# A change to a kernel

A Trainium2 kernel in raw Bass. Each change is traced through the code before it is run; then its result is given, and at the end why.

## The inputs

From the reference program:

~~~python
D_MODEL = 1024
BATCH = 1
SEQ = 256
DEPTH = 2
N_HEADS_ATTN = 8
HEAD_DIM = 64
N_KV_GROUPS = 2
HEADS_PER_GROUP = N_HEADS_ATTN // N_KV_GROUPS
D_ATTN = N_HEADS_ATTN * HEAD_DIM
D_KV = N_KV_GROUPS * HEAD_DIM
D_CONV = D_MODEL - D_ATTN
CONV_WIDTH = 3
CMP_BLOCK = 32
CMP_STRIDE = 16
CMP_OVERLAP = CMP_BLOCK // CMP_STRIDE
CMP_HIDDEN = 256
SEL_BLOCK = 64
SEL_RATIO = SEL_BLOCK // CMP_STRIDE
N_SELECT = 16
WINDOW = 512
Q_BLOCK = 128
ROPE_THETA = 500000.0
ROPE_DIM = HEAD_DIM // 4
D_FF = 2816
N_GATES = 3 * N_HEADS_ATTN
D_IN_PROJ = D_ATTN + 6 * D_KV + N_GATES + 3 * D_CONV
EPS = 1e-6
NEG_INF = -1e30
FORCE_SCORE = 1e9
MAX_POS_OFFSET = 1024
SCALE = 1.0 / math.sqrt(HEAD_DIM)
DEPTH_2 = 1
GRID_W = 64
CTX_LEN = 256
N_MOD = 6
F_GROUPS = 8
F_GROUP_DIM = 128
F_WIDTH = F_GROUPS * F_GROUP_DIM
D_INNER = 2 * D_MODEL
N_HEADS = D_INNER // HEAD_DIM
N_GROUPS = 4
HEADS_PER_GROUP_2 = N_HEADS // N_GROUPS
D_STATE = 128
BC_WIDTH = N_GROUPS * D_STATE
CONV_K = 5
CHUNK = 128
def setup_inputs(seed=0):
    out = dict(first_inputs(seed))
    for name, value in second_inputs(seed + 1).items():
        if name != "x":
            out[name + "_2"] = value
    return out
def setup_inputs(seed=0):
    import zlib
    import numpy as np
    out = dict(_drawn_inputs(seed))
    spreads = {}
    factors = {'cmp_pe_k': 8.0,
     'cmp_pe_v': 3.398,
     'ctx_2': 8.0,
     'c_ctx_2': 6.061,
     'b_mod_2': 3.707,
     'norm1_w_2': 7.136,
     'norm2_w_2': 3.548,
     'conv_b_2': 8.0,
     'd_skip_2': 64.0,
     'ssd_norm_w_2': 8.0,
     'b_router_2': 8.0,
     'b_gate_up_2': 8.0,
     'b_down_2': 42.027}
    for name, (base, spread) in spreads.items():
        noise = np.random.default_rng([zlib.crc32(name.encode()), seed]).standard_normal(out[name].shape)
        drawn = base * np.exp(spread * noise) if base else spread * noise
        out[name] = __import__('jax').numpy.asarray(drawn.astype(out[name].dtype))
    for name, factor in factors.items():
        out[name] = (out[name] * factor).astype(out[name].dtype)
    return out
~~~

## The kernel

This version passes the check below. Parts that the changes do not touch are left out, as marked.

~~~python
import numpy as np
import concourse.bass as bass
from concourse import mybir
F32 = mybir.dt.float32
F32R = mybir.dt.float32r
I32 = mybir.dt.int32
U32 = mybir.dt.uint32
ALU = mybir.AluOpType
ACT = mybir.ActivationFunctionType
AX = mybir.AxisListType
P = 128
SEQ = 256
MT = SEQ // P
D = 1024
KD = D // P
# ... lines 16 to 40 left out
N_EXP, TOP_K = 32, 4
N_MOD = 6
SLOTS = 64
ROUNDS = SEQ // SLOTS
SHARED = {name: sem for sem, names in {
# ... lines 46 to 48 left out
    "second_dve": "mod_T tap dt xw_c xw h1 h_decayed decay yo y_sum y z_mul AB_even uT_lo y_lo hx_lo g0 gated mix mix_lo o_gained",
    "second_act": "conv_silu turn_out softplus d_exp h0 cbT dec_exp z_out z_silu gate AB_odd uT_hi y_hi hx_hi g_out mix_hi masks",
    "second_pe": "conv_mm conv_turned cumsum state_c cb seg state off diag z_mm four_t four_d g_spread y_turned mix_turned",
    "router_pe": "logits_T logits counts W_turned shift_mm",
    "router_act": "top_exp WT",
# ... lines 54 to 65 left out
    def up(self, name, *key):
        step = 16 if name.startswith("dma_") else 1
        sem = self.sem(name)
        count = self.n[SHARED.get(name, name)] = self.n[SHARED.get(name, name)] + step
        if key:
            assert (name, key) not in self.marks, (name, key)
            self.marks[name, key] = count
        return sem, step
    def at(self, name, *key, back=0):
        sem, n = self.sem(name), self.known.get((name, key), 1)
        return sem, self.value(name, n, back)
# ... lines 77 to 112 left out
def constants():
# ... lines 114 to 116 left out
    c["ident"] = np.eye(P)
# ... lines 118 to 148 left out
    at, off = {}, 0
    for k, v in c.items():
        at[k] = (off, v.shape[1])
        off += v.shape[1]
    return at, np.concatenate([v.astype(np.float32) for v in c.values()], axis=1)
# ... lines 154 to 175 left out
        self.before, self.turn = before, before.turn + 1 if before else 1
class Kernel:
    def __init__(self, nc, t, known):
# ... lines 179 to 183 left out
        self.bank = [nc.alloc_psum_tensor(f"bank{i}", [P, 512], F32) for i in range(8)]
# ... lines 185 to 198 left out
        self.ident = self.const("ident")
# ... lines 200 to 204 left out
        at = self.nc.sbuf_base
# ... lines 206 to 263 left out
        sp, at, up = self.nc.sync, self.s.at, self.s.up
# ... lines 265 to 276 left out
    def act_split(self, n=1):
        act, at, up = self.nc.scalar, self.s.at, self.s.up
        for half in self.halves[self.act_half:self.act_half + n]:
            if half.h == 0:
                act.wait_ge(*at("dma_first_half", 0))
            elif half.j == 0 or half.h == 1:
                act.wait_ge(*at(f"dma_ring{half.chunk.slot}", half.chunk.c))
            if half.h >= 2:
                act.wait_ge(*at("half_used", half.h - 2))
            hi = self.split[half.buf][0][:, 0:half.k * half.width]
            act.copy(hi, self.part(half)).then_inc(*up("half_hi", half.h))
            self.act_half += 1
    def dve_split(self, n=1):
        dve, at, up = self.nc.vector, self.s.at, self.s.up
        for half in self.halves[self.dve_half:self.dve_half + n]:
            hi, lo = (v[:, 0:half.k * half.width] for v in self.split[half.buf])
            dve.wait_ge(*at("half_hi", half.h))
            dve.tensor_tensor(lo, self.part(half), hi.bitcast(F32), ALU.subtract).then_inc(
                *(self.freed_up(half.chunk.c) if half.ends_chunk else up("half_lo", half.h)))
            self.dve_half += 1
# ... lines 297 to 314 left out
        pe, at, up = self.nc.tensor, self.s.at, self.s.up
# ... lines 316 to 330 left out
    def pe_deep(self, actT, kt, part_ready, first=None, between=None):
        pe, at, up = self.nc.tensor, self.s.at, self.s.up
        k0 = 0
        while k0 < kt:
            if between and k0 in between:
                between[k0]()
            half, w = self.pe_take()
            whole = k0 + half.k < kt or first is None
            for m0 in range(1 if whole else MT):
                for k in range(half.k):
                    if part_ready(k0 + k) and m0 == 0:
                        pe.wait_ge(*at(*part_ready(k0 + k)))
                    for m in (range(MT) if whole else (m0,)):
                        for h in range(2):
                            mm = self.matmul3(self.bank[2 * m + h][:, :], actT,
                                              (slice(None), k0 + k, slice(m * P, (m + 1) * P)),
                                              w, (slice(None), k, slice(h * 512, (h + 1) * 512)),
                                              k0 + k == 0, k0 + k == kt - 1)
                if not whole and m0 == 0:
                    mm.then_inc(*up("first_tile", first))
            k0 += half.k
            mm.then_inc(*up("half_used", half.h))
        return "half_used", half.h
    def act_rstd(self, st, src, width, col):
        act, at, up = self.nc.scalar, self.s.at, self.s.up
# ... lines 356 to 361 left out
        pool, at, up = self.nc.gpsimd, self.s.at, self.s.up
# ... lines 363 to 368 left out
        pool, at, up = self.nc.gpsimd, self.s.at, self.s.up
# ... lines 370 to 375 left out
        act, at, up = self.nc.scalar, self.s.at, self.s.up
# ... lines 377 to 380 left out
        dve, at, up = self.nc.vector, self.s.at, self.s.up
# ... lines 382 to 384 left out
    def pe_turn(self, st, src, kt, waits):
        pe, at, up = self.nc.tensor, self.s.at, self.s.up
        for w in waits:
            pe.wait_ge(*at(*w))
        for q in range(kt // 2):
# ... lines 390 to 392 left out
            for k in (0, 1):
                for m in range(MT):
                    tr = pe.transpose(self.bank[b][:, k * SEQ + m * P:k * SEQ + (m + 1) * P],
                                      src[:, m, (2 * q + k) * P:(2 * q + k + 1) * P], self.ident)
            tr.then_inc(*up("turned", st, q))
    def act_turn_hi(self, st, gain, dst, kt):
        act, at, up = self.nc.scalar, self.s.at, self.s.up
# ... lines 400 to 411 left out
        dve, at, up = self.nc.vector, self.s.at, self.s.up
# ... lines 413 to 427 left out
    def pe_turn_x(self, st):
        pe, at, up = self.nc.tensor, self.s.at, self.s.up
        for m in range(MT):
            for h in range(2):
                pe.wait_ge(*at(*self.x_done(m, h)))
                for k in range(4):
                    tr = pe.transpose(self.bank[4 + 2 * m + h][:, k * P:(k + 1) * P],
                                      self.x[:, m, (4 * h + k) * P:(4 * h + k + 1) * P], self.ident)
                tr.then_inc(*up("turned", st, m, h))
    def act_turn_x(self, st, gain):
        act, at, up = self.nc.scalar, self.s.at, self.s.up
# ... lines 439 to 446 left out
        self.act_split(1)
        self.act_rstd(st, self.x, D, 0)
    def dve_turn_x(self, st, gain):
        dve, at, up = self.nc.vector, self.s.at, self.s.up
        for h in range(2):
            if h:
                self.dve_split(1)
# ... lines 454 to 462 left out
        act, at, up = self.nc.scalar, self.s.at, self.s.up
# ... lines 464 to 471 left out
        pool, at, up = self.nc.gpsimd, self.s.at, self.s.up
# ... lines 473 to 479 left out
        dve, at, up = self.nc.vector, self.s.at, self.s.up
# ... lines 481 to 503 left out
        at = self.layer * N_LAYER_COLS + LAYER_COLS[name][0]
# ... lines 505 to 513 left out
    def pe_ffn(self, st):
        pe, at, up = self.nc.tensor, self.s.at, self.s.up
        self.pe_turn_x(st)
        def hidden_turned(i, width):
            pe.wait_ge(*at("hid", st, i, MT - 1))
            for j2 in range(0, width // P, 2):
# ... lines 520 to 523 left out
                for j in (0, 1):
                    for m in range(MT):
                        tr = pe.transpose(self.bank[b][:, j * SEQ + m * P:j * SEQ + (m + 1) * P],
                                          self.hid[i % 2][:, m, (j2 + j) * P:(j2 + j + 1) * P], self.ident)
                tr.then_inc(*up("hid_turned", st, q))
# ... lines 529 to 543 left out
        self.down_done = self.pe_deep(self.hT, KF, lambda k: None if k % 2 else ("hT_lo", st, k // 2), st, between)
    def act_ffn(self, st):
        act, at, up = self.nc.scalar, self.s.at, self.s.up
        if not self.before:
            self.act_split(1)
# ... lines 549 to 557 left out
        for i in range(N_GU + 1):
            width = 512 if i < N_GU else FF_TAIL
            self.act_split(4 if i < N_GU else 2)
# ... lines 561 to 570 left out
            if i == 1 and not self.before:
# ... lines 572 to 574 left out
                act.copy(self.causal_r[:, 0:P], self.ident)
# ... lines 576 to 581 left out
        if self.last_ffn:
            self.act_split(3)
            self.act_context_turned()
            self.act_split(KF // 2 - 5)
        else:
            self.act_split(KF // 2 - 1)
        self.act_add_normed(st, self.down_done, 0.5)
    def dve_ffn(self, st):
        dve, at, up = self.nc.vector, self.s.at, self.s.up
        if not self.before:
            self.dve_split(1)
# ... lines 593 to 604 left out
        for i in range(N_GU + 1):
            width = 512 if i < N_GU else FF_TAIL
            self.dve_split(4 if i < N_GU else 2)
# ... lines 608 to 623 left out
        if self.last_ffn:
            self.dve_split(3)
            self.dve_context_turned()
            self.dve_split(KF // 2 - 5)
        else:
            self.dve_split(KF // 2 - 1)
        self.dve_add_normed(st)
    def ffn(self, st, before, pre, post_row, last_ffn=False):
        self.ffn_views()
        self.st, self.last_ffn = st, last_ffn
        self.before, self.gain = before, self.gain_of(pre)
# ... lines 635 to 640 left out
        act, at, up = self.nc.scalar, self.s.at, self.s.up
# ... lines 642 to 653 left out
        dve, at, up, last = self.nc.vector, self.s.at, self.s.up, self.s.last
# ... lines 655 to 686 left out
        dve, up, last = self.nc.vector, self.s.up, self.s.last
# ... lines 688 to 697 left out
        at = [0]
# ... lines 699 to 721 left out
        at[0] = scratch
# ... lines 723 to 732 left out
        pool, at, up = self.nc.gpsimd, self.s.at, self.s.up
# ... lines 734 to 754 left out
    def pe_turned(self, srcs, b, name, *key):
        for i, src in enumerate(srcs):
            for m in range(MT):
                tr = self.nc.tensor.transpose(self.bank[b][:, i * SEQ + m * P:i * SEQ + (m + 1) * P], src(m), self.ident)
        tr.then_inc(*self.s.up(name, *key))
    def pe_scores(self, st, i):
        pe, at, up, bank = self.nc.tensor, self.s.at, self.s.up, self.bank
# ... lines 762 to 777 left out
    def pe_turn_p(self, st, i):
        pe, at, up, bank = self.nc.tensor, self.s.at, self.s.up, self.bank
        b, m, g = self.units[i]
        pe.wait_ge(*at("p", st, i))
        for half in range(2):
# ... lines 783 to 786 left out
            for hh in (2 * half, 2 * half + 1):
                for kb in range(m + 1):
                    tr = pe.transpose(bank[4 + half][:, ((hh % 2) * 2 + kb) * P:((hh % 2) * 2 + kb + 1) * P],
                                      self.sc[i % 2][:, hh, kb * P:(kb + 1) * P], self.ident)
            tr.then_inc(*up("p_turned", st, i, half))
    def pe_values(self, st, i):
        pe, at, up = self.nc.tensor, self.s.at, self.s.up
# ... lines 794 to 805 left out
        pe, at, up = self.nc.tensor, self.s.at, self.s.up
# ... lines 807 to 823 left out
    def pe_mixer(self, st):
        pe, at, up, bank, ident = self.nc.tensor, self.s.at, self.s.up, self.bank, self.ident
# ... lines 826 to 852 left out
        for i in range(8):
# ... lines 854 to 858 left out
            elif i == 2:
# ... lines 860 to 865 left out
            elif i == 1:
                self.pe_compressed_kv(st)
                self.pe_mod_turn(st, 0)
            elif i == 2:
                self.pe_compressed_scores(st)
            else:
                if i == 4:
                    self.pe_compressed_p(st)
                elif i > 4 and i < 7:
# ... lines 875 to 881 left out
    def pe_turn_part(self, st, src, b):
        pe, up = self.nc.tensor, self.s.up
        for q in range(2):
            for k in (0, 1):
                for m in range(MT):
                    tr = pe.transpose(self.bank[b + q][:, k * SEQ + m * P:k * SEQ + (m + 1) * P],
                                      src[:, m, (2 * q + k) * P:(2 * q + k + 1) * P], self.ident)
            tr.then_inc(*up("turned", st, q))
    def pe_turn_u(self, st):
        pe, at = self.nc.tensor, self.s.at
# ... lines 892 to 895 left out
        pe, at = self.nc.tensor, self.s.at
# ... lines 897 to 901 left out
        pe, at, up = self.nc.tensor, self.s.at, self.s.up
# ... lines 903 to 925 left out
        pe, at, up, bank = self.nc.tensor, self.s.at, self.s.up, self.bank
# ... lines 927 to 936 left out
    def pe_compressed_turn(self, st):
        pe, at, up = self.nc.tensor, self.s.at, self.s.up
        pe.wait_ge(*at("cmp_hid", st))
        pe.wait_ge(*at("mod_copied", self.mod_at))
        for hb in range(2):
            tr = pe.transpose(self.bank[7][:, hb * 64:(hb + 1) * 64], self.hid_c[0:64, hb * P:(hb + 1) * P],
                              self.ident[0:64, 0:64])
        tr.then_inc(*up("cmp_turned", st))
    def pe_compressed_kv(self, st):
        pe, at, up, bank = self.nc.tensor, self.s.at, self.s.up, self.bank
# ... lines 947 to 956 left out
        pe, at, up, bank = self.nc.tensor, self.s.at, self.s.up, self.bank
# ... lines 958 to 965 left out
    def pe_compressed_p(self, st):
        pe, at, up = self.nc.tensor, self.s.at, self.s.up
        pe.wait_ge(*at("mod_copied", self.mod_at + 2))
        pe.wait_ge(*at("cmp_p", st))
        for m in range(MT):
            tr = pe.transpose(self.bank[7][:, m * P:(m + 1) * P], self.s_c[:, m].rearrange("p a b n -> p (a b n)"),
                              self.ident)
        tr.then_inc(*up("cmp_p_turned", st))
    def pe_compressed_o(self, st, m):
        pe, at, up = self.nc.tensor, self.s.at, self.s.up
# ... lines 976 to 980 left out
        pe, at, up, bank = self.nc.tensor, self.s.at, self.s.up, self.bank
# ... lines 982 to 996 left out
    def pe_mod_turn(self, st, n):
        pe, at, up, bank = self.nc.tensor, self.s.at, self.s.up, self.bank
# ... lines 999 to 1002 left out
        elif n == 2:
            pe.wait_ge(*at("cmp_pT", st))
        elif n in (3, 4):
# ... lines 1006 to 1011 left out
        dve, at, up = self.nc.vector, self.s.at, self.s.up
# ... lines 1013 to 1017 left out
        dve, at, up = self.nc.vector, self.s.at, self.s.up
# ... lines 1019 to 1025 left out
        act, at, up = self.nc.scalar, self.s.at, self.s.up
# ... lines 1027 to 1039 left out
        act, up = self.nc.scalar, self.s.up
# ... lines 1041 to 1043 left out
        act, at = self.nc.scalar, self.s.at
# ... lines 1045 to 1050 left out
        act, at, up = self.nc.scalar, self.s.at, self.s.up
# ... lines 1052 to 1055 left out
    def act_mixer(self, st):
        act, at, up, bank = self.nc.scalar, self.s.at, self.s.up, self.bank
        z = self.z
        self.act_turn_x(st, self.col["mix_pre"])
        self.act_split(2)
        self.act_z(st, 0, z[:, :, 0:512])
        self.act_split(2)
        self.act_z(st, 1, z[:, :, 512:1024])
        self.act_qT(st, 0)
        self.act_split(2)
# ... lines 1066 to 1070 left out
        self.act_split(2)
# ... lines 1072 to 1086 left out
        for i in range(8):
# ... lines 1088 to 1095 left out
            if i == 0:
                self.act_split(2)
            elif i in (1, 2):
                act.wait_ge(*at(*self.bg_done[i - 1]))
                self.act_evac(st, 5, self.bg, i - 1, 7)
            elif i == 3:
# ... lines 1102 to 1104 left out
            elif i == 4:
                act.wait_ge(*at("cmp_p_turned", st))
                act.copy(flat(self.pcT), bank[7][:, 0:SEQ]).then_inc(*up("cmp_pT", st))
            elif i == 5:
                self.act_split(1)
            elif i == 6:
                self.act_split(1)
# ... lines 1112 to 1121 left out
        self.act_split(1)
        self.act_turn_half((st, "o"), 0)
        self.act_split(1)
        self.act_split(1)
        self.act_add_normed(st, self.out_done, 1.0)
    def act_turn_half(self, st, k0):
        act, at, up = self.nc.scalar, self.s.at, self.s.up
# ... lines 1129 to 1137 left out
        dve, at, up = self.nc.vector, self.s.at, self.s.up
# ... lines 1139 to 1147 left out
        dve, at, up = self.nc.vector, self.s.at, self.s.up
# ... lines 1149 to 1157 left out
        dve, at, up, last = self.nc.vector, self.s.at, self.s.up, self.s.last
# ... lines 1159 to 1176 left out
        dve, at, up = self.nc.vector, self.s.at, self.s.up
# ... lines 1178 to 1184 left out
    def dve_mixer(self, st):
        dve, at, up, last, bank = self.nc.vector, self.s.at, self.s.up, self.s.last, self.bank
        att, z = self.att, self.z
        self.dve_turn_x(st, self.col["mix_pre"])
        self.dve_split(2)
# ... lines 1190 to 1197 left out
        self.dve_split(2)
        self.dve_split(2)
# ... lines 1200 to 1207 left out
        self.dve_split(2)
# ... lines 1209 to 1229 left out
        for i in range(8):
# ... lines 1231 to 1246 left out
            if i == 0:
                self.dve_compressed_turn(st)
                self.dve_split(2)
            elif i == 1:
                self.dve_compressed_kv(st)
                self.dve_mod_turn(0)
            elif i == 2:
                self.dve_compressed_scores(st)
            elif i == 3:
                self.dve_compressed_p(st)
                self.dve_conv_gate(st)
            elif i == 5:
                self.dve_compressed_o(st, 1)
            elif i == 6:
# ... lines 1261 to 1265 left out
            if i in (5, 6):
                self.dve_split(1)
# ... lines 1268 to 1272 left out
        self.dve_split(1)
        self.dve_turn_half((st, "o"), 0)
        self.dve_split(1)
        self.dve_split(1)
# ... lines 1277 to 1281 left out
        dve, at, up = self.nc.vector, self.s.at, self.s.up
# ... lines 1283 to 1288 left out
        dve, at, up = self.nc.vector, self.s.at, self.s.up
# ... lines 1290 to 1294 left out
        dve, at, up, last, att = self.nc.vector, self.s.at, self.s.up, self.s.last, self.att
# ... lines 1296 to 1310 left out
        dve, at, up, last, att = self.nc.vector, self.s.at, self.s.up, self.s.last, self.att
# ... lines 1312 to 1327 left out
        pool, at, up, last = self.nc.gpsimd, self.s.at, self.s.up, self.s.last
# ... lines 1329 to 1339 left out
        dve, at, up = self.nc.vector, self.s.at, self.s.up
# ... lines 1341 to 1345 left out
        self.before = before
# ... lines 1347 to 1352 left out
    def second_views(self):
        def w(off, *dims):
            return view(self.work, off, *dims)
        def wr(off, *dims):
            return view(self.work_r, off, *dims)
# ... lines 1358 to 1362 left out
        at = 1024 + n2 + N_COLS_2
        self.gain1, self.gain2 = w(at, 2, KD), w(at + 2 * KD, KD)
        self.ident_r, self.neg_r = wr(at + 3 * KD, P), [wr(at + 3 * KD + (1 + d) * P, P) for d in range(2)]
# ... lines 1366 to 1370 left out
        self.hx = [wr(14336, KD, SEQ), wr(16384, KD, SEQ)]
# ... lines 1372 to 1398 left out
        self.uT = [wr(3072 + j * 2048, KD, SEQ) for j in range(2)]
        self.yT = [wr(7168, 2 * KD, SEQ), wr(14336, 2 * KD, SEQ)]
        self.mix = w(18432, MT, D)
        self.mixT = self.uT
        self.ob = w(14336, MT, D)
        self.blocks = [("Bc", d, j, 16 + 4 * d + j) for d in range(2) for j in range(4)]
        self.blocks += [("Xc", g, j, 4 * g + j) for g in range(NG2) for j in range(4)]
# ... lines 1406 to 1411 stand in the diff
            n = 1 if u % 2 else 2
            self.pieces.append(range(p, p + n))
            p += n
        assert p == 24
    def pool_context(self):
        pool, up, t = self.nc.gpsimd, self.s.up, self.t
# ... lines 1418 to 1421 left out
    def act_context_norm(self):
        act, at, up = self.nc.scalar, self.s.at, self.s.up
# ... lines 1424 to 1427 left out
        for src, dst in ((self.ident, self.ident_r), (self.con["neg_f"], self.neg_r[0]), (self.con["neg_b"], self.neg_r[1])):
# ... lines 1429 to 1431 left out
        dve, at, up = self.nc.vector, self.s.at, self.s.up
# ... lines 1433 to 1439 left out
    def pe_turn_whole(self, st, src, waits):
        pe, at, up = self.nc.tensor, self.s.at, self.s.up
        for w in waits:
            pe.wait_ge(*at(*w))
        for q in range(KD // 2):
            for k in (0, 1):
                for m in range(MT):
                    tr = pe.transpose(self.bank[4 + q][:, k * SEQ + m * P:k * SEQ + (m + 1) * P],
                                      src[:, m, (2 * q + k) * P:(2 * q + k + 1) * P], self.ident)
            tr.then_inc(*up("turned", st, q))
    def act_turn_even(self, st, gain, shift, dst):
        act, at, up = self.nc.scalar, self.s.at, self.s.up
# ... lines 1452 to 1458 left out
        dve, at, up = self.nc.vector, self.s.at, self.s.up
# ... lines 1460 to 1481 left out
        pe, at, up, bank = self.nc.tensor, self.s.at, self.s.up, self.bank
# ... lines 1483 to 1494 left out
    def pe_conv_turn(self, n):
        pe, at, up = self.nc.tensor, self.s.at, self.s.up
        kind, a, j, block = self.blocks[n]
        pe.wait_ge(*at("conv_silu", n))
        before = [i for i in range(n) if i % 2 == n % 2 and self.conv_turns(i)]
        pe.wait_ge(*(at("turn_out", before[-1]) if before else at("hout", self.before, 1, n)))
        for t in range(1 if kind == "B" else MT):
            src = self.BT[a][:, j, a * P:(a + 1) * P] if kind == "B" else self.acc[n % 3][:, t * P:(t + 1) * P]
            tr = pe.transpose(self.bank[2 + n % 2][:, t * P:(t + 1) * P], src, self.ident)
        tr.then_inc(*up("conv_turned", n))
    def act_conv(self, n):
        act, at, up = self.nc.scalar, self.s.at, self.s.up
# ... lines 1507 to 1513 left out
        act, at, up = self.nc.scalar, self.s.at, self.s.up
# ... lines 1515 to 1527 left out
        dve, at, up, last = self.nc.vector, self.s.at, self.s.up, self.s.last
# ... lines 1529 to 1551 left out
        pe, at, up, bank = self.nc.tensor, self.s.at, self.s.up, self.bank
# ... lines 1553 to 1560 left out
        act, at, up, last = self.nc.scalar, self.s.at, self.s.up, self.s.last
# ... lines 1562 to 1571 left out
        act, at, up = self.nc.scalar, self.s.at, self.s.up
# ... lines 1573 to 1622 left out
    def pe_state_ctx(self, g):
        pe, at, up = self.nc.tensor, self.s.at, self.s.up
        if g == 0:
            pe.wait_ge(*at("turn_even", "x1", 5))
            pe.wait_ge(*at("turn_odd", "x1", 7))
        pe.wait_ge(*at("xw_c", g))
        for d in range(2):
            if g:
                pe.wait_ge(*at("h0", d, g - 1))
            for t in range(MT):
                mm = pe.matmul(self.bank[6 + d][:, :], self.Bc[d][:, t, g * P:(g + 1) * P], self.xw_c[d][t],
                               start=(t == 0), stop=(t == MT - 1))
            mm.then_inc(*up("state_c", d, g))
    def act_state_ctx(self, g):
        act, at, up = self.nc.scalar, self.s.at, self.s.up
        for d in range(2):
            act.wait_ge(*at("state_c", d, g))
            act.copy(self.h_st[d][:, g * 512:(g + 1) * 512], self.bank[6 + d][:, :]).then_inc(*up("h0", d, g))
# ... lines 1641 to 1653 left out
    def pe_projections(self):
# ... lines 1655 to 1658 left out
        for n in range(56):
            if n == 24:
                pe.wait_ge(*at("turn_even", "x1", 5))
                pe.wait_ge(*at("turn_odd", "x1", 7))
                self.pe_dt(1)
            self.pe_conv(n)
            if n in (1, 25):
# ... lines 1666 to 1673 stand in the diff
        act, at, up = self.nc.scalar, self.s.at, self.s.up
        for n in range(56):
            if n in (0, 24):
# ... lines 1677 to 1684 left out
            elif n == 3:
                self.act_scaled("x1", self.x, self.x1s, 4)
            elif n == 7:
# ... lines 1688 to 1695 stand in the diff
        self.act_conv_turn(55)
    def dve_projections(self):
        dve, at, up = self.nc.vector, self.s.at, self.s.up
        for n in range(56):
# ... lines 1700 to 1704 left out
            elif n in (2, 26):
                self.dve_dt_ends(n // 24)
            elif n in (3, 27):
# ... lines 1708 to 1710 left out
            elif n == 7:
# ... lines 1712 to 1728 left out
    def pe_piece(self, p):
# ... lines 1730 to 1744 left out
        elif j:
            mm.then_inc(*up("z_mm", c))
    def pe_unit(self, u):
# ... lines 1748 to 1758 left out
        for half in range(2):
            if u:
                pe.wait_ge(*at("dec_exp", u - 1, half))
            pe.matmul(bank[2 + half][:, :].rearrange("p (h l) -> p h l", h=4), self.ident_r, spread(self.neg_r[d], 1, 4),
# ... lines 1763 to 1790 left out
    def act_unit(self, u):
# ... lines 1792 to 1807 left out
        if u + 1 < 16:
            self.act_split(-(-self.pieces[u + 1].stop // 2) + self.first_piece - self.act_half)
        else:
            self.act_split(1)
# ... lines 1812 to 1817 left out
    def dve_unit(self, u):
# ... lines 1819 to 1839 left out
        if u + 1 < 16:
            self.dve_split(-(-self.pieces[u + 1].stop // 2) + self.first_piece - self.dve_half)
        else:
            self.dve_split(1)
# ... lines 1844 to 1861 left out
    def pe_dense(self):
# ... lines 1863 to 1878 left out
        for i, part in enumerate((2, 5)):
            for h in range(2):
                for k in range(4):
                    mm = pe.matmul(bank[4 + 2 * i + h][:, k * P:(k + 1) * P],
                                   self.mod_T[:, part, 4 * h + k, 0:1].broadcast_to([P, P]), self.ident,
# ... lines 1884 to 1886 left out
        for g in range(8):
            pe.wait_ge(*(at("uT_lo", g - 4) if g >= 4 else at("g_out", (2, 5)[g // 2], g % 2)))
            b = bank[4 + g % 4][:, 0:SEQ]
            pe.matmul(b, self.c_d, self.AB[:, g, 0:SEQ], start=True, stop=False)
# ... lines 1891 to 1907 stand in the diff
            for h in range(2):
                if m and h:
                    self.pe_shift()
                pe.wait_ge(*at("mix", m, h))
                for k in range(4):
                    tr = pe.transpose(bank[4 + 2 * m + h][:, k * P:(k + 1) * P],
                                      self.mix[:, m, (4 * h + k) * P:(4 * h + k + 1) * P], self.ident)
                tr.then_inc(*up("mix_turned", m, h))
        for m in range(MT):
# ... lines 1917 to 1922 stand in the diff
        while k0 < kt:
            half, w = self.pe_take()
            for m in range(MT):
# ... lines 1926 to 1955 left out
    def act_dense(self):
        act, at, up, bank = self.nc.scalar, self.s.at, self.s.up, self.bank
        self.act_split(1)
        self.act_z_silu(0)
        self.act_split(1)
        self.act_z_silu(1)
        self.act_split(1)
        self.act_gate(0)
        self.act_y_squares(0)
        self.act_split(1)
        self.act_y_squares(1)
        self.act_split(1)
# ... lines 1968 to 1971 left out
        self.act_split(2)
# ... lines 1973 to 1977 left out
        self.act_split(1)
        for g in range(8):
            act.wait_ge(*at("four_d", g))
            act.copy(self.uT[0][:, g, :], bank[4 + g % 4][:, 0:SEQ]).then_inc(*up("uT_hi", g))
        self.act_gate(3)
        self.act_split(1)
        gain = self.col2["ssd_norm"]
        for q in range(KD):
            act.wait_ge(*at("y_turned", q))
            for k in (2 * q, 2 * q + 1):
# ... lines 1988 to 1994 stand in the diff
                act.copy(self.mixT[0][:, 4 * h:4 * h + 4, m * P:(m + 1) * P],
                         bank[4 + 2 * m + h][:, :].rearrange("p (k n) -> p k n", k=4)).then_inc(*up("mix_hi", m, h))
            if m == 0:
                self.act_split(1)
        self.act_split(2)
    def dve_dense(self):
        dve, at, up, last, bank = self.nc.vector, self.s.at, self.s.up, self.s.last, self.bank
        self.dve_split(1)
        for m in range(MT):
# ... lines 2004 to 2006 left out
            self.dve_split(1)
        self.dve_split(2)
# ... lines 2009 to 2011 left out
        self.dve_split(3)
        for g in range(8):
            dve.wait_ge(*at("uT_hi", g))
            dve.tensor_tensor(self.uT[1][:, g, :], bank[4 + g % 4][:, 0:SEQ], self.uT[0][:, g, :].bitcast(F32),
                              ALU.subtract).then_inc(*up("uT_lo", g))
        self.dve_split(1)
        gain = self.col2["ssd_norm"]
        for q in range(KD):
            dve.wait_ge(*at("y_hi", q))
            for k in (2 * q, 2 * q + 1):
# ... lines 2022 to 2028 stand in the diff
        for m in range(MT):
            for h in range(2):
                cols = slice(h * 512, (h + 1) * 512)
                dve.tensor_tensor(g0[:, m, cols], g0[:, m, cols], bank[2 * m + h][:, :], ALU.mult).then_inc(*up("g0", m, h))
        self.dve_split(8)
# ... lines 2034 to 2056 left out
        self.dve_split(3)
# ... lines 2058 to 2083 left out
    def act_second(self):
        self.act_projections()
        self.act_split(1)
# ... lines 2087 to 2089 left out
    def dve_second(self):
        self.dve_projections()
        self.dve_split(1)
# ... lines 2093 to 2107 left out
    def moe_views(self):
# ... lines 2109 to 2120 left out
        self.bias, self.b_down = take(2 * D), take(D)
        self.xg, self.a, self.aT, self.yb = take(KD, SLOTS), take(512), take(4, 2, SLOTS), take(512)
        self.Pm, self.PW, self.PT, self.sel = take(MT, SLOTS), take(MT, 2 * SLOTS), take(MT * P), take(SLOTS)
# ... lines 2124 to 2126 left out
        self.end, self.WT, self.W4, self.by_group = take(MT, D), take(MT * P), take(MT, TOP_K, N_EXP), take(SEQ)
# ... lines 2128 to 2131 left out
    def pool_router(self):
        pool, at, up, t = self.nc.gpsimd, self.s.at, self.s.up, self.t
        pool.wait_ge(*at("mix_turned", 1, 1))
        pool.dma_start(self.b_down[0:N_EXP, :], t["b_down"]).then_inc(*up("dma_b_down", 0))
        pool.dma_start(self.bias[0:N_EXP, :], t["b_gate_up"]).then_inc(*up("dma_bias", 0))
        pool.memset(self.yb, 0.0).then_inc(*up("zeros"))
        pool.memset(self.PT, 0.0).then_inc(*up("zeros"))
        pool.memset(self.rank, -1000.0).then_inc(*up("zeros"))
        pool.memset(self.weight, 0.0).then_inc(*up("zeros", 0))
# ... lines 2141 to 2147 left out
            mm = pe.matmul(self.bank[4][:, 0:N_EXP], self.mod_T[:, 3, k, 0:1].broadcast_to([P, P]), w_r[:, k, :],
                           start=(k == 0), stop=(k == KD - 1))
        mm.then_inc(*up("shift_mm", 0))
    def dve_shift(self):
# ... lines 2152 to 2157 stand in the diff
        for m in range(MT):
            for h in range(2):
                pe.wait_ge(*at("x_new", "second", m, h))
                for k in range(4):
# ... lines 2162 to 2167 stand in the diff
            pe.wait_ge(*at("turn_odd", "h2", h))
        for kk in range(2):
            for j in range(4):
                mm = pe.matmul(bank[0][32 * j:32 * j + 32, 0:SEQ], w_r[:, 2 * j + kk, :], self.h2T[:, 2 * j + kk, :],
                               start=(kk == 0), stop=(kk == 1))
        mm.then_inc(*up("logits_T", 0))
        pe.wait_ge(*at("route", "by_group"))
        for m in range(MT):
# ... lines 2176 to 2181 stand in the diff
        pe.matmul(bank[2][:, 32:64], con["ones"], M[:, 0, :], start=False, stop=True).then_inc(*up("counts", 0))
        pe.matmul(bank[3][:, 0:64], con["ones"], flat(M), start=True, stop=True).then_inc(*up("counts", 1))
    def pe_b_down(self):
        pe, at, up, bank = self.nc.tensor, self.s.at, self.s.up, self.bank
        pe.wait_ge(*at("route", "W"))
# ... lines 2187 to 2198 stand in the diff
        act, at, up, last, bank = self.nc.scalar, self.s.at, self.s.up, self.s.last, self.bank
        for h in range(2):
            act.wait_ge(*at("turned", "h2", 0, h))
            for k in range(4):
# ... lines 2203 to 2219 left out
    def act_b_down(self):
        act, at, up = self.nc.scalar, self.s.at, self.s.up
        act.wait_ge(*at("W_turned", 0))
        act.copy(self.WT[0:N_EXP, :], self.bank[2][0:N_EXP, 0:MT * P]).then_inc(*up("WT", 0))
    def dve_router(self):
# ... lines 2225 to 2258 left out
        dve.wait_ge(*at("zeros", 0))
# ... lines 2260 to 2276 left out
        for r in range(1, ROUNDS):
            dve.tensor_scalar(self.over[:, r:r + 1], sums[:, 6:7], r * SLOTS + 0.5, 1.0 if r == 1 else 0.0, ALU.is_gt,
# ... lines 2279 to 2283 left out
    def dve_rounds(self):
        dve, up, last = self.nc.vector, self.s.up, self.s.last
        for r in range(1, ROUNDS):
            cols = slice(r * N_EXP, (r + 1) * N_EXP)
            dve.tensor_scalar(self.rank[:, :, cols], self.rank[:, :, 0:N_EXP], -float(r * SLOTS), None,
# ... lines 2289 to 2298 left out
    def pe_gather(self, key):
        pe, up, bank = self.nc.tensor, self.s.up, self.bank
        for k in range(KD):
            for m in range(MT):
                mm = pe.matmul(bank[k // 4][:, k * SLOTS:(k + 1) * SLOTS], self.xs[:, m, k * P:(k + 1) * P], self.Pm[:, m, :],
# ... lines 2304 to 2306 left out
    def act_gather(self, key):
        act, at, up = self.nc.scalar, self.s.at, self.s.up
        act.wait_ge(*at("gathered", key, 0))
        for k in range(4):
            i = act.activation(self.xg[:, k, :], self.bank[0][:, k * SLOTS:(k + 1) * SLOTS], ACT.Identity,
                               scale=self.gain2[:, k:k + 1], bias=self.mod_T[:, 3, k, 0:1])
        i.then_inc(*up("xg_left", key))
    def dve_gather(self, key):
        dve, at, up = self.nc.vector, self.s.at, self.s.up
        dve.wait_ge(*at("gathered", key, 1))
        for k in range(4, KD):
            i = dve.tensor_scalar(self.xg[:, k, :], self.bank[1][:, k * SLOTS:(k + 1) * SLOTS], self.gain2[:, k:k + 1],
                                  self.mod_T[:, 3, k, 0:1], ALU.mult, ALU.add)
        i.then_inc(*up("xg_right", key))
    def dve_choose(self, column, key):
        for m in range(MT):
            i = self.nc.vector.tensor_scalar(self.Pm[:, m, :], self.con["slot"][:, 1:SLOTS + 1], self.rank[:, m, column], None,
                                             ALU.is_equal)
        i.then_inc(*self.s.up("Pm", key))
    def dve_weigh(self, e, column, key):
        dve, up = self.nc.vector, self.s.up
        slot2 = spread(self.con["slot"][:, 1:SLOTS + 1], 1, 2)
# ... lines 2329 to 2331 left out
        dve.tensor_copy(self.sel[0:N_EXP, :], self.con["row_of"][0:N_EXP, e].broadcast_to([N_EXP, SLOTS])).then_inc(
            *up("PW", key))
    def pe_scatter(self, name, stop):
        for m in range(MT):
            for h in range(2):
                rows = slice(h * SLOTS, (h + 1) * SLOTS)
                mm = self.nc.tensor.matmul(self.bank[4 + 2 * m + h][:, :], self.PT[rows, m * P:(m + 1) * P],
                                           self.yb[rows, :], start=False, stop=stop)
        mm.then_inc(*self.s.up(name, 0))
    def pe_pair(self, q, bank, lhsT, k0, start, stop):
        self.nc.tensor.wait_ge(*self.s.at(f"dma_w{q}", "next", back=1))
        w = self.slots[q].rearrange("p (k n) -> p k n", k=4)
        for k in range(4):
            for h in range(2):
                mm = self.nc.tensor.matmul(self.bank[bank][h * SLOTS:(h + 1) * SLOTS, :], lhsT(k0 + k),
                                           w[:, k, h * 512:(h + 1) * 512], start=start and k == 0, stop=stop and k == 3)
        mm.then_inc(*self.s.up(f"w_used{q}", 0))
    def pe_expert(self):
# ... lines 2350 to 2352 left out
        for part in range(2):
# ... lines 2354 to 2357 left out
            for h in range(2):
                mm = pe.matmul(bank[part][h * SLOTS:(h + 1) * SLOTS, :], self.sel[0:N_EXP, :],
                               self.bias[0:N_EXP, part * D + h * 512:part * D + (h + 1) * 512], start=False, stop=True)
            mm.then_inc(*up("gate_up", part))
        pe.wait_ge(*at("yb", 0, back=1))
        pe.wait_ge(*at("PT", 0, back=1))
        self.pe_scatter("scattered", False)
        for m in range(MT):
            tr = pe.transpose(bank[2][:, m * P:(m + 1) * P], self.PW[:, m, :], self.ident)
        tr.then_inc(*up("PW_turned", 0))
        pe.wait_ge(*at("a", 0))
        for j in range(4):
            tr = pe.transpose(bank[3][:, j * P:(j + 1) * P], self.a[:, j * P:(j + 1) * P], self.ident)
        tr.then_inc(*up("a_turned", 0))
# ... lines 2372 to 2374 left out
        pe.wait_ge(*at("PT", 0))
        for c in range(2):
            self.pe_pair(4 + c, 2, lambda k: self.aT[:, k % 4, k // 4, :], 4 * c, c == 0, c == 1)
    def act_expert(self):
# ... lines 2379 to 2382 left out
        act.copy(self.PT, bank[2][:, 0:MT * P]).then_inc(*up("PT", 0))
# ... lines 2384 to 2387 left out
        act.copy(self.yb, bank[2][:, :]).then_inc(*up("yb", 0))
# ... lines 2389 to 2401 left out
    def before_experts(self):
# ... lines 2403 to 2414 left out
        self.nc.scalar.wait_ge(*at("zeros", 0))
        act.sem_inc(*lead("yb", 1))
        act.sem_inc(*lead("PT", 1))
# ... lines 2418 to 2421 left out
    def sp_first_expert(self):
        sp, at, up = self.nc.sync, self.s.at, self.s.up
        for q in (2, 5, 0, 1, 3, 4):
# ... lines 2425 to 2428 left out
            elif q == 5:
                sp.wait_ge(*at("mix_turned", 1, 1))
            elif q >= RING:
# ... lines 2432 to 2463 left out
            pool.wait_ge(*at("final", m))
            pool.dma_start(t["out"][m * P:(m + 1) * P, :], self.end[:, m, :]).then_inc(*up("dma_out", m))
        pool.wait_ge(*at("dma_out", MT - 1))
# ... lines 2467 to 2472 stand in the diff
            for h in range(2):
                rows = slice(h * SLOTS, (h + 1) * SLOTS)
                mm = pe.matmul(self.bank[4 + 2 * m + h][:, :], self.PT[rows, m * P:(m + 1) * P], self.yb[rows, :],
# ... lines 2476 to 2569 left out
def lay_out_1(i):
    n_ffn = 2 * N_GU + 1 + N_DOWN
    stream = np.zeros((DEPTH, N_LAYER_CHUNKS, P, CHUNK), np.float32)
    cols = np.zeros((DEPTH, P, N_LAYER_COLS), np.float32)
# ... lines 2574 to 2601 left out
def lay_out_2(i):
# ... lines 2603 to 2605 left out
    stream = np.zeros((12 + 4 + 1 + 4 + 10 + 8, P, CHUNK), np.float32)
# ... lines 2607 to 2628 left out
    cols = np.zeros((P, N_COLS_2), np.float32)
    for k, (a, m) in COLS_2.items():
        cols[:, a:a + m] = parts[k]
    stream3 = np.zeros((N_EXP * 6 + 6, P, CHUNK), np.float32)
# ... lines 2633 to 2639 left out
    return {
# ... lines 2641 to 2643 left out
        "b_down": np.ascontiguousarray(i["b_down_2"][0]), "final_norm": np.ascontiguousarray(i["final_norm_w_2"]),
    }
def build_program(make, tensors):
    known = {}
    for _ in range(2):
# ... lines 2649 to 2666 left out
~~~

## The check

Each version is built for the chip and then run in the instruction-level simulator with its race detector on. The run must end, and the outputs must be finite and agree with the reference within bounds. A version can fail by a data race, a semaphore race, a deadlock, NaN or inf, wrong values, a read of memory that it has not written, or a refusal by the build. The simulator fills memory that was never written with NaN and refuses most reads of bytes that still belong to an earlier tile.

## Change 1, to the kernel above

~~~diff
--- before.py
+++ after.py
@@ -1406,6 +1406,7 @@
         self.blocks += [(k, d, j, b + 4 * d + j) for d in range(2) for k, b in (("B", 16), ("C", 24)) for j in range(4)]
         self.blocks += [("X", g, j, 4 * g + j) for g in range(NG2) for j in range(4)]
         self.shifted = w(13632, N_EXP)
+        self.w_of_none = wr(at + 3 * KD + P, SEQ)
         self.units = [(d, m, g) for g in range(NG2) for d, m in ((0, 0), (1, 1), (0, 1), (1, 0))]
         self.pieces, p = [], 0
         for u in range(16):
@@ -1666,8 +1667,8 @@
                 self.pe_cumsum(n // 24)
             if n == 7:
                 self.pe_turn_whole("x1", self.x1s, [("scaled0", "x1"), ("scaled1", "x1"), ("dt", "ends", 0)])
-            if n in (15, 19, 23, 27):
-                self.pe_state_ctx((n - 15) // 4)
+            if n in (16, 20, 24, 28):
+                self.pe_state_ctx((n - 16) // 4)
         self.pe_conv_turn(54)
         self.pe_conv_turn(55)
     def act_projections(self):
@@ -1688,8 +1689,8 @@
                 self.act_turn_even("x1", self.gain1[:, 0], self.mod_T[:, 0, :, 0], self.src[1])
             elif n in (2, 26):
                 self.act_dt(n // 24)
-            elif n in (15, 19, 23, 27):
-                self.act_state_ctx((n - 15) // 4)
+            elif n in (16, 20, 24, 28):
+                self.act_state_ctx((n - 16) // 4)
             elif n == 50:
                 act.copy(self.hx[0], self.src[1]).then_inc(*up("hx_hi", 0))
         self.act_conv_turn(54)
@@ -1891,17 +1892,11 @@
             pe.matmul(b, self.s_d, self.AB[:, g, SEQ:2 * SEQ], start=False, stop=True).then_inc(*up("four_d", g))
         for m in range(MT):
             pe.wait_ge(*at("z_mul", m))
-        for q in range(KD):
-            pe.wait_ge(*(at("y_lo", q - 4) if q >= 4 else at("uT_lo", 4 + q)))
-            for k in (0, 1):
-                for m in range(MT):
-                    tr = pe.transpose(bank[4 + q % 4][:, k * SEQ + m * P:k * SEQ + (m + 1) * P],
-                                      self.y[:, m, (2 * q + k) * P:(2 * q + k + 1) * P], self.ident)
-            tr.then_inc(*up("y_turned", q))
+        self.pe_y_turned(range(4))
         for c in (2, 3):
             for m in range(MT):
                 pe.wait_ge(*at("gate", c, m))
-        self.four_done = self.pe_deep(self.uT, KD, lambda k: ("uT_lo", k))
+        self.four_done = self.pe_deep(self.uT, KD, lambda k: ("uT_lo", k), None, {4: lambda: self.pe_y_turned(range(4, KD))})
         pe.wait_ge(*at("y_lo", KD - 1))
         self.ssd_done = self.pe_tiles(self.yT, 2 * KD, 4, lambda m, k: None, "ssd")
         for m in range(MT):
@@ -1917,6 +1912,15 @@
             for h in range(2):
                 pe.wait_ge(*at("g0", m, h))
         self.o_done = self.pe_tiles(self.mixT, KD, 0, lambda m, k: ("mix_lo", m, k // 4), "w_o")
+    def pe_y_turned(self, qs):
+        pe, at, up = self.nc.tensor, self.s.at, self.s.up
+        for q in qs:
+            pe.wait_ge(*(at("y_lo", q - 4) if q >= 4 else at("uT_lo", 4 + q)))
+            for k in (0, 1):
+                for m in range(MT):
+                    tr = pe.transpose(self.bank[4 + q % 4][:, k * SEQ + m * P:k * SEQ + (m + 1) * P],
+                                      self.y[:, m, (2 * q + k) * P:(2 * q + k + 1) * P], self.ident)
+            tr.then_inc(*up("y_turned", q))
     def pe_tiles(self, actT, kt, bank0, ready, first):
         pe, at, up = self.nc.tensor, self.s.at, self.s.up
         k0 = 0
@@ -1988,7 +1992,9 @@
                 i = act.activation(self.yT[0][:, k, :], bank[4 + q % 4][:, (k % 2) * SEQ:(k % 2 + 1) * SEQ], ACT.Identity,
                                    scale=gain[:, k:k + 1])
             i.then_inc(*up("y_hi", q))
-        self.act_split(11)
+            if q == 3:
+                self.act_split(1)
+        self.act_split(10)
         for m in range(MT):
             for h in range(2):
                 act.wait_ge(*at("mix_turned", m, h))
@@ -2022,7 +2028,9 @@
                 i = dve.scalar_tensor_tensor(self.yT[1][:, k, :], bank[4 + q % 4][:, (k % 2) * SEQ:(k % 2 + 1) * SEQ],
                                              gain[:, k:k + 1], self.yT[0][:, k, :].bitcast(F32), ALU.mult, ALU.subtract)
             i.then_inc(*up("y_lo", q))
-        self.dve_split(3)
+            if q == 3:
+                self.dve_split(1)
+        self.dve_split(2)
         g0, g1 = self.gates2
         dve.wait_ge(*at(*self.four_done))
         dve.wait_ge(*at("gate", 3, 1))
@@ -2152,6 +2160,9 @@
         dve, at, up = self.nc.vector, self.s.at, self.s.up
         dve.wait_ge(*at("shift_mm", 0))
         dve.tensor_tensor(self.shifted, self.bank[4][:, 0:N_EXP], self.col2["b_router"], ALU.add).then_inc(*up("shifted", 0))
+    def pe_keep(self, n, b):
+        for _ in range(n):
+            self.nc.tensor.matmul(self.bank[b][:, 0:SEQ], self.ident_r, self.w_of_none, start=True, stop=True)
     def pe_router(self):
         pe, at, up, bank = self.nc.tensor, self.s.at, self.s.up, self.bank
         pe.wait_ge(*at("shifted", 0))
@@ -2162,6 +2173,7 @@
                     tr = pe.transpose(bank[4 + 2 * m + h][:, k * P:(k + 1) * P],
                                       self.x[:, m, (4 * h + k) * P:(4 * h + k + 1) * P], self.ident)
                 tr.then_inc(*up("turned", "h2", m, h))
+            self.pe_keep(12 if m else 6, 0)
         w_r = self.col2["w_router"].rearrange("p (k n) -> p k n", k=KD)
         for h in range(2):
             pe.wait_ge(*at("turn_even", "h2", h))
@@ -2176,6 +2188,11 @@
             mm = pe.matmul(bank[1][:, m * N_EXP:(m + 1) * N_EXP], self.by_group[:, m * P:(m + 1) * P],
                            self.con["row_of"][:, 0:N_EXP], start=True, stop=True)
         mm.then_inc(*up("logits", 0))
+        pe.wait_ge(*at("zeros", 0))
+        for m in range(MT):
+            for h in range(2):
+                pe.matmul(bank[4 + 2 * m + h][:, :], self.PT[0:SLOTS, m * P:(m + 1) * P], self.yb[0:SLOTS, :], start=True,
+                          stop=False)
         pe.wait_ge(*at("route", "M"))
         con, M = self.con, self.M
         pe.matmul(bank[2][:, 0:64], con["before"], flat(M), start=True, stop=False)
@@ -2187,12 +2204,6 @@
         for m in range(MT):
             tr = pe.transpose(bank[2][0:N_EXP, m * P:(m + 1) * P], self.W[:, m, :], self.ident)
         tr.then_inc(*up("W_turned", 0))
-        pe.wait_ge(*at("dma_b_down", 0))
-        pe.wait_ge(*at("WT", 0))
-        for m in range(MT):
-            for h in range(2):
-                mm = pe.matmul(bank[4 + 2 * m + h][:, :], self.WT[0:N_EXP, m * P:(m + 1) * P],
-                               self.b_down[0:N_EXP, h * 512:(h + 1) * 512], start=True, stop=False)
         pe.wait_ge(*at("dma_bias", 0))
         pe.wait_ge(*at("zeros", 0))
     def act_router(self):
@@ -2467,6 +2478,12 @@
     def pe_end(self):
         pe, after, up = self.nc.tensor, self.s.after_loop, self.s.up
         turns = pe.value_load(self.stat_i[0:1, 0:1], min_val=1, max_val=ROUNDS) * N_EXP
+        pe.wait_ge(*self.s.at("dma_b_down", 0))
+        pe.wait_ge(*self.s.at("WT", 0))
+        for m in range(MT):
+            for h in range(2):
+                pe.matmul(self.bank[4 + 2 * m + h][:, :], self.WT[0:N_EXP, m * P:(m + 1) * P],
+                          self.b_down[0:N_EXP, h * 512:(h + 1) * 512], start=False, stop=False)
         pe.wait_ge(*after("yb", (0,), turns))
         pe.wait_ge(*after("PT", (0,), turns))
         for m in range(MT):
~~~

### Trace

1. Hunks in order.
- `w_of_none`: a new F32R view, SEQ = 256 columns at `at + 3*KD + P`.
- `pe_state_ctx` and `act_state_ctx` move from n = 15, 19, 23, 27 to n = 16, 20, 24, 28 (banks 6, 7; `state_c`, `h0`).
- `pe_dense`: y transposes q = 0..3 go before `pe_deep`; q = 4..7 go inside it at k0 = 4 (banks 4..7; `y_turned`, `y_lo`).
- `act_dense` and `dve_dense`: one split moves to after q == 3.
- `pe_keep`: filler matmuls into bank 0 in `pe_router`.
- `pe_router`: `start=True` matmuls of `PT` and `yb` into banks 4..7, after `zeros`.
- `pe_b_down` loses two waits and four matmuls, which move to `pe_end` with `start=False`.

2. `w_of_none` bytes. `neg_r[d]` starts at `at + 3*KD + (1+d)*P`, so the 256 columns are exactly `neg_r[0]` and `neg_r[1]`. `act_context_norm` writes them together with `ident_r`, and `pe_unit` read both earlier on the PE, so their first writes are ordered. Both operands are F32R through `wr`. The shapes are [128,128] by [128,256], and the output of 256 fp32 fits one bank. Whether `moe_views` lays a new buffer over those bytes is in left-out lines 2109 to 2120.

3. `pe_state_ctx` at n = 24. The loop head at n = 24 does `pe.wait_ge(*at("turn_even", "x1", 5))` and then `self.pe_dt(1)`. State g = 2 now comes after `pe_dt(1)` and `pe_conv(24)`; before, it came at n = 23. It writes banks 6 and 7 after waiting on `h0` (d, 1). The bank that `pe_dt` uses is left out, and so is the bank of `pe_cumsum(1)` at n = 25, so a clash with the copy `h0` (d, 2) cannot be tested.

4. The ACT chain at n = 24. The loop opens with `if n in (0, 24):` and the chain goes on with `elif n == 3`, `elif n == 7`, `elif n in (2, 26)` and `elif n in (16, 20, 24, 28)`. If the last branch belongs to that first `if`, n = 24 is consumed there and `act_state_ctx(2)` is never emitted. The eight lines 1677 to 1684 are left out. The PE order shows `pe_dt(1)`, then `pe_conv(n)`, then the per-n branches. The ACT loop ends with `act_conv_turn(54)` and `act_conv_turn(55)`, so it must also call `act_conv(n)` unconditionally inside the loop. The printed lines from `elif n == 50` to `self.act_conv_turn(54)` hold no such call. Lines 1685 to 1694 are all branches. The unconditional call therefore sits in lines 1677 to 1684, after `if n in (0, 24):` and before `elif n == 3`. An unconditional statement ends the first `if`, so a second `if` (probably n in (1, 25)) heads the chain. With that structure n = 24 reaches `act_state_ctx(2)`, and the skip does not occur.

5. Order at n = 24 on ACT: the `if n in (0, 24)` work (after `pe_dt(1)`), then the conv work, then the wait on `state_c` (d, 2). The PE issues dt, conv(24) and state(2) in the same order. `xw_c` g comes from the DVE in left-out lines and is merely waited on one trip later. `h0` (d, g-1) is emitted four trips earlier. No cycle is visible.

6. `pe_deep` with `between`. `uT` has kt = 8 and `first=None`, so `whole` is true. The key 4 fires only if k0 equals 4. The split counts need checking: the mix GEMM with kt = 8 and 1024 columns takes halves of `half.k`, and FFN down uses `KF // 2` halves, which gives `half.k` = 2. So k0 runs 0, 2, 4, 6 and the key 4 is met.

7. Does the split supply cause a deadlock? Name the uT halves H0..H3. The PE runs y 0..3, H0, H1, y 4..7, H2, H3. ACT's `act_split` of half h waits on `half_used` (h-2).
- In the old code the PE did all eight turns before H0, while ACT finished all `y_hi` before `act_split(11)`. At most two halves could be split ahead, so H0 and H1 at most were ready.
- In the new code ACT does `y_hi` 0..3 and then one split. If both were pre-split, that split is H2 and waits on `half_used` H0, which the PE gives before y 4..7. ACT then does `y_hi` 4..7 and splits H3, which waits on H1 used.
- The DVE does `y_lo` 0..3, splits H2, then `y_lo` 4..7. The PE's turn q = 4 needs `y_lo` 0, which is already issued.
- If only H0 were pre-split, the moved split is H1, which is needed before k0 = 4 and supplied in time.
- `act_split(1)` before the uT loop and `act_split(1)` after `act_gate(3)` match two halves ahead. The totals stay 1 + 10 = 11 and 1 + 2 = 3.
Either case runs through.

8. Banks in that stretch. `pe_deep` writes banks 0..3 and the turns write banks 4..7. Reuse of bank 4 + q%4 is closed by `at("y_lo", q - 4)`, and `y_lo` follows `y_hi`. `pe.wait_ge(*at("y_lo", KD - 1))` still precedes the ssd tiles in bank 4.

9. `pe_keep` into bank 0. The last earlier content of banks 0..3 is the `w_o` output, `self.pe_tiles(self.mixT, KD, 0, ...)`, and by the layout `bank0 + 2m + h` bank 0 holds m = 0, h = 0. The first keep comes after `pe.wait_ge(*at("x_new", "second", m, h))` for m = 0 and both h, which is the residual formed from banks 0 and 1. If `x_new` is the last read of bank 0, that wait closes the write. The readers are in left-out lines. The later `logits_T` matmuls use `start=(kk == 0)` and overwrite their quadrants. The Trainium skill, "PSUM — Partial Sum Buffer", states that matmuls write PSUM in issue order, so the filler lands first.

10. Zero-opening of banks 4..7. The readers of the h2 transposes are closed by the waits `turn_even` and `turn_odd` "h2" h, earlier in `pe_router`. `zeros` 0 marks the fourth memset on the Pool queue. `yb` and `PT` are the first two memsets, and the count at the fourth increment requires all four, so the wait covers both. `PT[0:64, 128 cols]` against `yb[0:64, 512]` gives [128,512] of zeros, with every written-bit set. The old `pe_scatter` had the same operand forms with `start=False`.

11. Does anything touch banks 4..7 between the opening and the experts? `counts` uses banks 2 and 3, and `W_turned` uses bank 2. The PE's reads of `PT` and `yb` come before ACT's later `act.copy(self.PT, ...)`, which follows `PW_turned` from a later PE instruction. That holds transitively.

12. Removed waits: `dma_b_down` and `WT`. The `WT` wait also ordered ACT's read `act.copy(self.WT[0:N_EXP, :], self.bank[2][0:N_EXP, 0:MT * P])` before later PE writes to bank 2. In `pe_expert` the first such write is `pe.transpose(bank[2][:, m * P:(m + 1) * P], self.PW...)`. Ahead of it stands `pe.wait_ge(*at("yb", 0, back=1))`. On the first trip this is met by `act.sem_inc(*lead("yb", 1))` in `before_experts`. The same page warns that a sequencer increment waits only for dispatch, not for completion, so that lead does not order the WT copy. The gate_up matmuls need `xg`, and `act_gather` increments `xg_left` on an ACT engine instruction. If `act_b_down` precedes that gather on ACT's FIFO queue, the PE's wait on `xg_left` closes the pair. The call order is left out, and the gather reads `xs` and `Pm`, so the first gather could also precede the copy.

13. `pe_end`. `WT` and `b_down` must survive the loop. They are separate `take` allocations, and no loop line shown writes them. The waits refer to `router_act` and `dma_b_down` counts fixed before the loop. The sum is zero, plus the scatters, plus the bias term, so only the order of addition changes.

14. Weighing. No fault is certain on the printed lines. The riskiest point is the bank 2 pair of step 12, closed only if the `xg_left` wait follows the WT copy. Next come the filler in bank 0, closed by the `x_new` wait, and the bank use around n = 24. The forecast is a pass, with a data race the likeliest failure.

Verdict before the run: it passes the check (chance of passing: 57 in 100).

### Result

The version failed with a data race.

~~~text
PsumBankConflict: PSUM bank conflict (core 0): PE WRITE(bank2) and the earlier Activation READ(bank2) both use PSUM bank 2, partitions 0-31, and nothing orders them: the earlier instruction is Activation instruction #948 and engine PE is only synchronized with Activation instructions through #947.
Prior Instruction I-12850 : ACT TensorCopy wait:S[router_pe]>=6 out=[dt.float32@work_set+16384:[[23456, 32], [1, 256]]] in=[dt.float32@bank2_set:[[512, 32], [1, 256]]]  update:S[router_act]++1
Current Instruction I-13036 :  PE Matmult out=[dt.float32@bank2_set:[[512, 128], [1, 128]]] in=[dt.float32@consts_set:[[466, 128], [1, 128]], dt.float32@work_set+12416:[[23456, 128], [1, 128]]] start_tensor_calc=True stop_tensor_calc=True is_transpose=True tile_size=(128, 128) tile_position=(0, 0) 
~~~

## Trying a fix

Step 12 found it: without `WT` in `pe_b_down`, ACT #948, the copy from bank 2 after `router_pe` >= 6, is unordered before the `PW` transpose in `pe_expert`; PE reaches only #947. PE must wait on that copy before the expert's bank 2 writes; the old place does so once.

~~~diff
--- before.py
+++ after.py
@@ -2205,4 +2205,5 @@
             tr = pe.transpose(bank[2][0:N_EXP, m * P:(m + 1) * P], self.W[:, m, :], self.ident)
         tr.then_inc(*up("W_turned", 0))
+        pe.wait_ge(*at("WT", 0))
         pe.wait_ge(*at("dma_bias", 0))
         pe.wait_ge(*at("zeros", 0))
~~~

The restored wait on `WT` counts the increment on the ACT copy itself, so every later PE write to bank 2 follows that read. The copy needs only `W_turned`, which PE has already issued, and the passing version waited here too, so no deadlock arises. No count or space changes. The bias matmuls stay in `pe_end`. What remains is a hidden fault in the loop or in `pe_end`, whose waits and left-out readers have not been reached. Chance of passing: 85 in 100.

The patched version passed the check.

The run confirms that the restored wait on `WT` closes the bank 2 pair; it cures the fault, though the patched version was not run on a chip. The PE again waits for the copy before the expert loop, while the bias matmuls and the `dma_b_down` wait stay in `pe_end`. The `WT` wait left there is now redundant and could be dropped. The other hunks were not tested alone.

## Why change 1 failed

The rule is in the Trainium skill, "PSUM — Partial Sum Buffer": accesses by two engines to one bank and 32-partition quadrant need a semaphore between them. Before the change, `pe.wait_ge(*at("WT", 0))` in `pe_b_down` served the bias matmuls and also supplied that order.

A chip is exposed too: an overlap raises `PSUM_COLLISION`, and a late copy would read PW data into `WT`. Whether the timing overlaps there is not run.

The trace in hindsight. Step 12 named this pair and left it open: "If `act_b_down` precedes that gather on ACT's FIFO queue, the PE's wait on `xg_left` closes the pair." Step 14 still forecast a pass, resting on a call order and a wait that are not printed. The message rules that closure out.

The printed code shows the lost order, but not that nothing else closed the pair: lines 2350 to 2352 and 2354 to 2357 of `pe_expert` and the call order are left out, and the message settles it. The diff removes the only printed wait on `WT` before the loop. The waits printed in `pe_b_down` and `pe_expert` between `W_turned` and the transpose are `dma_bias`, `zeros` and the `back=1` waits on `yb` and `PT`, and step 12 itself found that a lead does not order the copy.

Step 10's "the count at the fourth increment requires all four" stands: each of the four printed memsets on the Pool queue raises `zeros` by one, and `up` marks key 0 with the running count. The filler in bank 0 (step 9) and the move to n = 24 (steps 3 to 5) stand in the patched version, a simulator pass only.

To carry over. When a block moves and takes a wait on a PSUM evacuation with it, find the next PE write to that bank and quadrant and look for an order after the evacuating copy: a wait on the increment of that copy, or of a later compute instruction or explicit drain of its engine (a `sem_inc` alone, like the lead in step 12, does not count), or a chain of such waits. If only an unseen order could close the pair, count it as open and do not rest a pass on it.
